# A change to a kernel

A Trainium2 kernel in raw Bass. Each change is traced through the code before it is run; then its result is given, and at the end why.

## The inputs

From the reference program:

~~~python
D_MODEL = 1024
BATCH = 1
SEQ = 2048
DEPTH = 1
D_LRU = D_MODEL // 2
D_CM = D_MODEL - D_LRU
D_MIX = D_LRU + D_CM
LRU_HEADS = 8
LRU_HEAD_DIM = D_LRU // LRU_HEADS
CM_GROUPS = 8
CONV_SHORT = 4
CONV_LONG = 31
LRU_C = 8.0
D_FF = ((8 * D_MODEL + 3 * 256 - 1) // (3 * 256)) * 256
D_IN = 2 * D_LRU + 2 * D_CM
EPS = 1e-6
kernel_name = "hymba_style_rglru_conformer_hybrid"
_drawn_inputs = setup_inputs
def setup_inputs(seed: int = 0) -> dict:
    key = jax.random.key(seed)
    ks = jax.random.split(key, 24)
    f32 = jnp.float32
    def nrm(k, shape, fan_in, scale=1.0):
        return jax.random.normal(k, shape, f32) * (scale * fan_in ** -0.5)
    def gain(k, shape):
        return 1.0 + 0.05 * jax.random.normal(k, shape, f32)
    def bias(k, shape):
        return 0.02 * jax.random.normal(k, shape, f32)
    u = jax.random.uniform(ks[9], (DEPTH, D_LRU), f32, 0.9, 0.999)
    a0 = u ** (1.0 / LRU_C)
    lru_lambda = jnp.log(a0) - jnp.log1p(-a0)
    return {
        "x": jax.random.normal(ks[0], (BATCH, SEQ, D_MODEL), f32),
        "norm_mix": gain(ks[1], (DEPTH, D_MODEL)),
        "w_in": nrm(ks[2], (DEPTH, D_MODEL, D_IN), D_MODEL),
        "conv4_w": nrm(ks[3], (DEPTH, CONV_SHORT, D_LRU), CONV_SHORT),
        "conv4_b": bias(ks[4], (DEPTH, D_LRU)),
        "gate_a_w": nrm(ks[5], (DEPTH, LRU_HEADS, LRU_HEAD_DIM, LRU_HEAD_DIM), LRU_HEAD_DIM),
        "gate_a_b": bias(ks[6], (DEPTH, D_LRU)),
        "gate_x_w": nrm(ks[7], (DEPTH, LRU_HEADS, LRU_HEAD_DIM, LRU_HEAD_DIM), LRU_HEAD_DIM),
        "gate_x_b": bias(ks[8], (DEPTH, D_LRU)),
        "lru_lambda": lru_lambda,
        "dw31_w": nrm(ks[10], (DEPTH, CONV_LONG, D_CM), CONV_LONG),
        "dw31_b": bias(ks[11], (DEPTH, D_CM)),
        "cm_ln_g": gain(ks[12], (DEPTH, D_CM)),
        "cm_ln_b": bias(ks[13], (DEPTH, D_CM)),
        "out_norm_lru": gain(ks[14], (DEPTH, D_LRU)),
        "out_norm_cm": gain(ks[15], (DEPTH, D_CM)),
        "w_out": nrm(ks[16], (DEPTH, D_MIX, D_MODEL), D_MIX, 0.5),
        "norm_ffn": gain(ks[17], (DEPTH, D_MODEL)),
        "w_gate": nrm(ks[18], (DEPTH, D_MODEL, D_FF), D_MODEL),
        "w_up": nrm(ks[19], (DEPTH, D_MODEL, D_FF), D_MODEL),
        "w_down": nrm(ks[20], (DEPTH, D_FF, D_MODEL), D_FF, 0.5),
        "norm_final": gain(ks[21], (D_MODEL,)),
    }
def setup_inputs(seed=0):
    import zlib
    import numpy as np
    out = dict(_drawn_inputs(seed))
    spreads = {}
    factors = {'gate_a_b': 8.0,
     'gate_x_b': 8.0,
     'dw31_b': 4.316,
     'cm_ln_g': 2.988,
     'cm_ln_b': 8.0,
     'out_norm_lru': 4.092,
     'out_norm_cm': 3.473,
     'norm_ffn': 3.088}
    for name, (base, spread) in spreads.items():
        noise = np.random.default_rng([zlib.crc32(name.encode()), seed]).standard_normal(out[name].shape)
        drawn = base * np.exp(spread * noise) if base else spread * noise
        out[name] = __import__('jax').numpy.asarray(drawn.astype(out[name].dtype))
    for name, factor in factors.items():
        out[name] = (out[name] * factor).astype(out[name].dtype)
    return out
~~~

## The kernel

This version passes the check below. Parts that the changes do not touch are left out, as marked.

~~~python
from contextlib import ExitStack
import concourse.bass as bass
from concourse import mybir
ALU = mybir.AluOpType
ACT = mybir.ActivationFunctionType
F32 = mybir.dt.float32
F32R = mybir.dt.float32r
BF16 = mybir.dt.bfloat16
P = 128
TILE = 512
KIB = 1024
EPS = 1e-6
LRU_C = 8.0
SCRATCH = 1024
def hybrid_block(nc, x, norm_mix, w_in, conv4_w, conv4_b, gate_a_w, gate_a_b, gate_x_w, gate_x_b,
                 lru_lambda, dw31_w, dw31_b, cm_ln_g, cm_ln_b, out_norm_lru, out_norm_cm,
                 w_out, norm_ffn, w_gate, w_up, w_down, norm_final, out):
    S, D = x.shape[1], x.shape[2]
    CH = conv4_b.shape[1]
    NJ = CH // P
    KD = D // P
# ... lines 22 to 24 left out
    HALF = 2 * TILE
    NH = S // HALF
    NS = HALF // TILE
    NT = S // P
    TPH = HALF // P
    UNITS = NH * NJ
    PPAIRS = 2 * UNITS
    FI = F // P // 2
    WOQ = KD // 2
# ... lines 34 to 39 left out
    w_out_r = w_out.rearrange("a (k p) n -> p (a k) n", p=P)
    w_gate_r = w_gate.rearrange("a (k p) n -> p (a k) n", p=P)
    w_up_r = w_up.rearrange("a (k p) n -> p (a k) n", p=P)
    w_down_r = w_down.rearrange("a (k p) n -> p (a k) n", p=P)
    R_DW, R_DWB = 0, TAPS31
    R_C4 = R_DWB + 1
    R_C4B = R_C4 + TAPS4
    R_BA, R_BX, R_LAM, R_LNG, R_LNB, R_ONL, R_ONC = range(R_C4B + 1, R_C4B + 8)
# ... lines 48 to 53 stand in the diff
    x2_scr = nc.dram_tensor("x2_scr", [NT, P, D], F32).ap()
    with ExitStack() as ctx:
        base = (nc.sbuf_base + 63) // 64 * 64
        def at(name, shape, dt, offset):
            return nc.alloc_sbuf_tensor_at(name, shape, dt, offset=base + offset)
        def sem(name):
            return ctx.enter_context(nc.semaphore(name))
        h_hi = at("h_hi", [P, KD, HALF], F32R, 0)
        h_lo = at("h_lo", [P, KD, HALF], F32R, 32 * KIB)
        wo_hi = at("wo_hi", [P, KD, D], F32R, 0)
        wo_lo = at("wo_lo", [P, KD, D], F32R, 32 * KIB)
# ... lines 65 to 78 left out
        f_raw = [at(f"f_raw{s}", [P, 2, HALF], F32, o * KIB) for s, o in enumerate((136, 160))]
        f_hi = [at(f"f_hi{s}", [P, 2, HALF], F32R, o * KIB) for s, o in enumerate((120, 0))]
        f_lo = [at(f"f_lo{s}", [P, 2, HALF], F32R, o * KIB) for s, o in enumerate((64, 80))]
        wd_raw = [at(f"wd_raw{s}", [P, 2, D], F32, o * KIB) for s, o in enumerate((184, 208))]
# ... lines 83 to 88 left out
        w_hi = [at(f"w_hi{s}", [P, 2, KD, P], F32R, (64 + 16 * s) * KIB) for s in range(2)]
        w_lo = [at(f"w_lo{s}", [P, 2, KD, P], F32R, (72 + 16 * s) * KIB) for s in range(2)]
# ... lines 91 to 97 left out
        w_raw = [at(f"w_raw{s}", [P, 2, KD, P], F32, (128 + 8 * s) * KIB) for s in range(2)]
        h2t = [at(f"h2t{s}", [P, KD, P], F32, (136 + 4 * s) * KIB) for s in range(2)]
        uw = at("uw", [P, HALF], F32, 144 * KIB)
        su = at("su", [P, HALF], F32, 148 * KIB)
# ... lines 102 to 110 stand in the diff
        glu = [at(f"glu{s}", [P, HALF + 32], F32, 184 * KIB + 4224 * (1 + s)) for s in range(2)]
        row = [at(f"row{n}", [P, D], F32, (168 + 4 * n) * KIB) for n in range(4)]
        nd = [at(f"nd{m}", [P, NJ, TILE], F32, o * KIB) for m, o in enumerate((168, 64, 144, 64))]
        nrs = [at(f"nrs{m}", [P, TILE], F32, o * KIB) for m, o in enumerate((176, 88, 94, 88))]
# ... lines 115 to 143 left out
        ps = [ctx.enter_context(nc.psum_tensor(f"ps{b}", [P, TILE], F32)) for b in range(4)]
        acc = ctx.enter_context(nc.psum_tensor("acc", [P, HALF], F32))
        ps += [acc[:, 0:TILE], acc[:, TILE:HALF]]
        ps += [ctx.enter_context(nc.psum_tensor(f"ps{b}", [P, TILE], F32)) for b in (6, 7)]
        ps = [b[:, :] for b in ps]
# ... lines 149 to 154 left out
        s_part = sem("par_transposed")
        s_parc = sem("par_copied")
# ... lines 157 to 165 left out
        s_aux_done = [sem(f"aux_done{b}") for b in range(2)]
        s_rr = sem("r_ready")
        s_w = [sem(f"w_loaded{s}") for s in range(2)]
        s_whi = sem("w_hi_ready")
# ... lines 170 to 175 stand in the diff
        s_two = sem("two_minus_p_ready")
        s_conv4 = sem("conv4_done")
# ... lines 178 to 191 left out
        s_fin = sem("unit_final")
        s_dst = [sem(f"d_stored{s}") for s in range(2)]
        s_yst = [sem(f"y_stored{s}") for s in range(2)]
# ... lines 195 to 197 left out
        s_dc = sem("centred")
# ... lines 199 to 208 left out
        s_rsts = sem("rms_cm_read")
        s_rms = sem("rms_ready")
        s_yswst = [sem(f"swish_stored{m}") for m in range(S // TILE)]
        s_yl = [sem(f"y_loaded{s}") for s in range(2)]
        s_yhi = sem("y_hi_ready")
        s_ylo = sem("y_lo_ready")
        s_out = [sem(f"out_bank_done{b}") for b in range(4)]
# ... lines 216 to 221 left out
        s_h2st = [sem(f"h2_stored{n}") for n in range(2)]
# ... lines 223 to 229 stand in the diff
        s_mraw = [sem(f"matrix_loaded{b}") for b in range(2)]
# ... lines 231 to 239 left out
        s_fst = [sem(f"f_stored{n}") for n in range(4)]
# ... lines 241 to 248 stand in the diff
        s_wdlo = sem("wd_lo_ready")
# ... lines 250 to 256 left out
        MATS = NH * MH
# ... lines 258 to 269 stand in the diff
        NORM_BETWEEN = (0, 1, 2)
# ... lines 271 to 280 left out
        def aux_g(u, st):
            return (TPH if u < NJ - 1 else NT) + NS * u + st
        FOLDS = [(0, "mean"), (0, "lru"), (0, "var"), (1, "var"), (1, "cm")]
        FOLDS += [(2, "mean"), (2, "var"), (2, "lru"), (3, "mean"), (2, "cm"), (3, "var"), (3, "lru"), (3, "cm")]
# ... lines 285 to 291 stand in the diff
        block = ctx.enter_context(nc.Block())
        @block.sync
        def _(sp_):
            def load_pair_from(q, a, b):
                sp_.dma_start(w_raw[q % 2][:, 0], a).then_inc(s_w[q % 2], 16)
                sp_.dma_start(w_raw[q % 2][:, 1], b).then_inc(s_w[q % 2], 16)
# ... lines 298 to 308 left out
            def store_d(u):
                h, j = divmod(u, NJ)
                sp_.wait_ge(s_conv31, u + 1)
                sp_.dma_start(d_scr[j, :, h * HALF:(h + 1) * HALF], dst[u % 2][:, :]).then_inc(s_dst[u % 2], 16)
            def store_y(u):
                h, j = divmod(u, NJ)
                sp_.wait_ge(s_fin, u + 1)
                sp_.dma_start(y_scr[j, :, h * HALF:(h + 1) * HALF], gel[u % 2][:, :]).then_inc(s_yst[u % 2], 16)
# ... lines 317 to 335 left out
            def load_norm(m):
                cols = slice(m * TILE, (m + 1) * TILE)
                sp_.dma_start(nd[m][:, :, :], d_scr[:, :, cols].rearrange("j p s -> p j s")).then_inc(s_nld[m], 16)
                sp_.dma_start(ny[m][:, :, :], y_scr[:, :, cols].rearrange("j p s -> p j s")).then_inc(s_nld[m], 16)
            def store_swish(m):
                cols = slice(m * TILE, (m + 1) * TILE)
                sp_.wait_ge(s_ysw, NJ * (m + 1))
                sp_.dma_start(d_scr[:, :, cols].rearrange("j p s -> p j s"), nd[m][:, :, :]).then_inc(s_yswst[m], 16)
            def units_stored(n):
# ... lines 345 to 361 stand in the diff
                cols = slice(w * P, (w + 1) * P)
                sp_.dma_start(y_raw[yb(w)][:, 0:NJ], y_scr[:, :, cols].rearrange("j p s -> p j s")).then_inc(s_yl[w % 2], 16)
                sp_.dma_start(y_raw[yb(w)][:, NJ:KD], d_scr[:, :, cols].rearrange("j p s -> p j s")).then_inc(s_yl[w % 2], 16)
            def load_residual(w):
                if w >= 4:
                    sp_.wait_ge(s_x2st[w % 2], 16 * ((w - 4) // 2 + 1))
                sp_.dma_start(row[w % 4][:, :], xr[w]).then_inc(s_xr[w % 4], 16)
# ... lines 369 to 377 left out
            def load_matrix(m, i=None):
# ... lines 379 to 381 left out
                if i is None:
                    cols = [slice(m // 2 % FI * 2 * P + n * P, m // 2 % FI * 2 * P + (n + 1) * P) for n in range(2)]
                else:
                    cols = [bass.ds(i * (2 * P) + n * P, P) for n in range(2)]
                for n, (k, c) in enumerate(((hi, 0), (lo, 0), (hi, 1), (lo, 1))):
                    sp_.dma_start(m_raw[b][:, n], source[:, k, cols[c]]).then_inc(s_mraw[b], 16)
# ... lines 388 to 434 stand in the diff
                        store_swish(m)
# ... lines 436 to 442 stand in the diff
                    sp_.wait_ge(s_rm1, 2)
                    load_norm(3)
                if 1 <= w < NT - 1:
# ... lines 446 to 480 left out
            for h in range(NH):
# ... lines 482 to 494 left out
                with sp_.Fori(QUADS[-1] + 2 if h == 0 else 0, FI - 1) as i:
                    next_matrices(h, i, i)
                    store_f(h, bass.ds(i, 1), i)
                if h + 1 < NH:
                    next_matrices(h, FI - 1, FI - 1)
# ... lines 500 to 517 stand in the diff
                store_f(h, FI - 1, FI - 1)
# ... lines 519 to 528 stand in the diff
# ... lines 529 to 553 left out
        def _(pool):
# ... lines 555 to 611 left out
            def scan_input(u):
                pool.wait_ge(s_root, u + 1)
                pool.wait_ge(s_ic, u + 1)
                g.tensor_tensor(su[:, :], su[:, :], cv[u % 2][:, :], ALU.mult).then_inc(s_sic, 1)
            def fold(m, what):
                into = ny[m] if what == "lru" else nsq[m]
                source = nd[m] if what == "mean" else into
                pool.wait_ge(*{"mean": (s_nld[m], 32), "lru": (s_sqy, m + 1), "var": (s_sq, m + 1),
                               "cm": (s_sq2, m + 1)}[what])
# ... lines 621 to 626 stand in the diff
                    fold(0, "mean")
                if u == N0 + 1:
                    fold(0, "lru")
                    fold(0, "var")
                if 2 * u + 2 < PPAIRS:
                    split_lo(2 * u + 2)
                if u >= 1:
# ... lines 634 to 639 stand in the diff
                pool.wait_ge(s_chi, u + 1)
                g.tensor_tensor(c_lo[:, :], cv[u % 2][:, :], f32(c_hi[:, :]), ALU.subtract).then_inc(s_clo, 1)
                if 2 * u + 3 < PPAIRS:
# ... lines 643 to 669 stand in the diff
                        fold(m, "lru")
                    if w - first == 4:
                        fold(m, "cm")
# ... lines 673 to 738 left out
        def _(act):
            a = nc.scalar
            steps = [0]
            def step(ins):
                steps[0] += 1
                ins.then_inc(s_act, 1)
                act.wait_ge(s_act, steps[0])
# ... lines 746 to 764 left out
            def squares_lru(m):
                act.wait_ge(s_nld[m], 32)
                a.activation(ny[m][:, :, :], ny[m][:, :, :], ACT.Square).then_inc(s_sqy, 1)
            def squares_cm(m):
                act.wait_ge(s_dc, m + 1)
                a.activation(nsq[m][:, :, :], nd[m][:, :, :], ACT.Square).then_inc(s_sq, 1)
# ... lines 771 to 858 left out
            def two_minus(u):
                act.wait_ge(s_p, u + 1)
                a.activation(su[:, :], uw[:, :], ACT.Identity, scale=-1.0, bias=two[:, 0:1]).then_inc(s_two, 1)
            def root(u):
                act.wait_ge(s_q, u + 1)
                a.activation(su[:, :], su[:, :], ACT.Sqrt).then_inc(s_root, 1)
                a.activation(uw[:, :], uw[:, :], ACT.Identity, scale=-1.0, bias=1.0).then_inc(s_a, 1)
            def c_split(u):
                act.wait_ge(s_conv4, u + 1)
# ... lines 868 to 873 stand in the diff
# ... lines 874 to 885 left out
            for u in range(UNITS):
# ... lines 887 to 893 left out
# ... lines 894 to 901 stand in the diff
# ... lines 902 to 904 left out
# ... lines 905 to 911 stand in the diff
# ... lines 912 to 914 left out
                if u == NJ - 1:
# ... lines 916 to 928 stand in the diff
                if u == N0 + 1:
                    norm_std(0, 7)
# ... lines 931 to 970 stand in the diff
                    a.copy(h2t[w % 2][:, 4 * b:4 * b + 4], ps[6 + b].rearrange("p (k s) -> p k s", k=4)
                           ).then_inc(s_h2c, 1)
# ... lines 973 to 979 left out
            def raw_hi(m, b, count):
                act.wait_ge(s_mraw[b], 64 * count)
                a.copy(b_hi[b][:, :, :, :], m_raw[b][:, 0:3]).then_inc(s_mhi, 1)
            def sums_hi(m, b):
                act.wait_ge(s_t, 4 * m + 4)
                a.copy(t_hi[b][:, :, :, :], t_sum[b][:, :, :, :]).then_inc(s_mhi, 1)
# ... lines 986 to 992 stand in the diff
                        squares_lru(m)
                        squares_cm(m)
                    if w - first == 2:
                        norm_std(m, 5)
                    if w - first == 3:
                        norm_rms_lru(m, 5)
# ... lines 999 to 1012 stand in the diff
# ... lines 1013 to 1015 left out
            act.wait_ge(s_out[3], NT)
# ... lines 1017 to 1037 left out
            def copy_p5(m, i, b, first=False):
# ... lines 1039 to 1043 left out
                a.copy(p5s[:, :], BANK_Z).then_inc(s_copy, 1)
            def copy_u2(m, i, b, first=False):
# ... lines 1046 to 1048 left out
                elif not first:
# ... lines 1050 to 1056 stand in the diff
                    act.wait_ge(s_pr[6], m)
# ... lines 1058 to 1083 left out
            def up_block(m, i, first=False, ends=None):
# ... lines 1085 to 1096 left out
                    chunks_hi(0, 0, 1, (s_pr[0], MATS), (s_pr[1], MATS))
# ... lines 1098 to 1107 stand in the diff
            gate_block(0, 0, first=True, starts=0)
# ... lines 1109 to 1140 left out
        def _(dve):
            v = nc.vector
            steps = [0]
            def step(ins):
                steps[0] += 1
                ins.then_inc(s_dve, 1)
                dve.wait_ge(s_dve, steps[0])
# ... lines 1148 to 1206 left out
            def norm_scale(m):
                dve.wait_ge(s_nstd, m + 1)
                step(v.reciprocal(nrs[m][:, :], nrs[m][:, :]))
                dve.wait_ge(s_sq, m + 1)
                v.tensor_tensor(nd[m][:, :, :], nd[m][:, :, :], nrs[m][:, None, :].broadcast_to([P, NJ, TILE]),
                                ALU.mult).then_inc(s_dn, 1)
# ... lines 1213 to 1216 left out
            def scan(u):
# ... lines 1218 to 1223 left out
                v.tensor_tensor_scan(cv[s][:, :], uw[:, :], su[:, :], 0.0 if h == 0 else hl[:, j:j + 1],
                                     ALU.mult, ALU.add).then_inc(s_h, 1)
# ... lines 1226 to 1240 stand in the diff
                if w % 4 == 0:
# ... lines 1242 to 1244 left out
                for group in range(2):
                    for dh in range(2):
                        e = 2 * group + dh
                        cols = slice(dh * TILE, (dh + 1) * TILE)
# ... lines 1249 to 1254 left out
            def conv31(u):
# ... lines 1256 to 1258 left out
                for k in range(TAPS31):
# ... lines 1260 to 1270 left out
                    if u == UNITS - 1 and place == ROW0_AT:
                        norm_rms(0)
# ... lines 1273 to 1280 stand in the diff
                    if k == 0:
                        dve.wait_ge(s_glu, (NS + 1) * (u + 1))
                        if u >= 1:
                            dve.wait_ge(s_conv31, u)
                        ins = v.tensor_scalar(acc[:, :], t[:, 0:HALF], col(j, R_DW), col(j, R_DWB), ALU.mult, ALU.add)
# ... lines 1286 to 1314 left out
            def weight_sum(m, b, n, loaded=None):
# ... lines 1316 to 1321 left out
                in0, in1 = ((raw[:, 3], raw[:, 1]), (raw[:, 2], raw[:, 3]), (raw[:, 2], t[:, 0]),
# ... lines 1323 to 1332 stand in the diff
                    dve.wait_ge(s_gmix, 32)
# ... lines 1334 to 1336 left out
                v.scalar_tensor_tensor(out=hn[w % 2][:, :], in0=row[w % 4][:, :], scalar=rstd[:, w:w + 1],
                                       in1=g_row[:, :], op0=ALU.mult, op1=ALU.mult).then_inc(s_hn, 1)
# ... lines 1339 to 1418 left out
            DOWN = (2, 3, 6, 7, 4, 5, 0, 1)
# ... lines 1420 to 1443 left out
        def _(pe):
            def product(bank, lhs, rhs, chunks, start=True, stop=True, before=None, more=False):
                for n, c in enumerate(chunks):
                    if before:
                        before(c)
                    first, last = start and n == 0, stop and n == len(chunks) - 1
                    pe.matmul(bank, lhs[0](c), rhs[0](c), start=first, stop=False, skip_group_check=more)
                    pe.matmul(bank, lhs[0](c), rhs[1](c), start=False, stop=False, skip_group_check=more)
                    mm = pe.matmul(bank, lhs[1](c), rhs[0](c), start=False, stop=last, skip_group_check=more)
                return mm
# ... lines 1454 to 1473 left out
            def free_aux(b, use):
                turned = sum(aux_x(g) < use for g in range(NT))
                gates = sum(aux_g(u, st) < use for u in range(UNITS) for st in range(NS))
                if turned:
                    pe.wait_ge(s_hlo, 2 * (turned - 1) + b + 1)
                if gates:
                    pe.wait_ge(s_rr if b == 0 else s_ir, gates)
# ... lines 1481 to 1500 left out
            def norm_mean(m, bank):
                norm_rows(m, "mean", bank, s_mean)
# ... lines 1503 to 1516 left out
            def project(q):
# ... lines 1518 to 1523 left out
                def turn(st, e, k):
# ... lines 1525 to 1534 left out
                    if r == 0 and (st, e, k) in TURN_REST:
# ... lines 1536 to 1542 stand in the diff
                    pe.wait_ge(s_gws, 2)
                if u == N0:
                    pe.wait_ge(s_dc, 1)
                if u == N0 + 1:
                    pe.wait_ge(s_rsty, 1)
                    pe.wait_ge(s_nstd, 1)
                if u == N0 + 2:
                    pe.wait_ge(s_rsts, 1)
            def gates_tile(u, st):
                j = u % NJ
                cols = slice(st * TILE, (st + 1) * TILE)
                for e in range(2):
                    free_aux(e, aux_g(u, st))
                    product(ps[6 + e], (lambda c: gw_hi[:, j, e], lambda c: gw_lo[:, j, e]),
                            (lambda c: c_hi[:, cols], lambda c: c_lo[:, cols]), range(1)
                            ).then_inc(s_aux_done[e], 1)
            for u in range(UNITS):
                project(2 * u)
                if u >= 1:
                    gates_ready(u - 1)
                    gates_tile(u - 1, 0)
# ... lines 1564 to 1572 stand in the diff
                    if w:
                        pe.wait_ge(s_h2c, 2 * (w - 1) + b + 1)
                    else:
                        pe.wait_ge(s_nstd if b == 0 else s_rsty, 2)
                    for k in range(4):
# ... lines 1578 to 1585 stand in the diff
                if w == NORM_STEP[2] + 1:
                    pe.wait_ge(s_conv31, UNITS)
# ... lines 1588 to 1601 left out
            for w in range(NT):
                b = yb(w)
                pe.wait_ge(s_ylo, w + 1)
# ... lines 1605 to 1612 stand in the diff
                        if w:
                            pe.wait_ge(s_outf[e], w)
                        product(ps[e],
# ... lines 1616 to 1627 stand in the diff
# ... lines 1628 to 1679 left out
            DOWN = (2, 3, 6, 7, 4, 5, 0, 1)
# ... lines 1681 to 1721 left out
~~~

## The check

Each version is built for the chip and then run in the instruction-level simulator with its race detector on. The run must end, and the outputs must be finite and agree with the reference within bounds. A version can fail by a data race, a semaphore race, a deadlock, NaN or inf, wrong values, a read of memory that it has not written, or a refusal by the build. The simulator fills memory that was never written with NaN and refuses most reads of bytes that still belong to an earlier tile.

## Change 1, to the kernel above

~~~diff
--- before.py
+++ after.py
@@ -48,6 +48,7 @@
     NR = R_ONC + 1
     d_scr = nc.dram_tensor("d_scr", [NJ, P, S], F32).ap()
     y_scr = nc.dram_tensor("y_scr", [NJ, P, S], F32).ap()
+    wo_scr = nc.dram_tensor("wo_scr", [2, KD, P, D], F32).ap()
     h2_scr = nc.dram_tensor("h2_scr", [NH, P, KD, HALF], F32).ap()
     hs_scr = nc.dram_tensor("hs_scr", [4, P, KD // 2, TILE], F32).ap()
     f_scr = nc.dram_tensor("f_scr", [NH, FI, P, 2, HALF], F32).ap()
@@ -102,9 +103,12 @@
         ib = at("ib", [P, HALF], F32, 152 * KIB)
         sg = at("sg", [P, HALF], F32, 156 * KIB)
         dst = [at(f"dst{s}", [P, HALF], F32, (160 + 4 * s) * KIB) for s in range(2)]
-        y_raw = [at(f"y_raw{n}", [P, KD, P], F32, o * KIB) for n, o in enumerate((90, 112, 144, 148))]
-        y_hi = [at(f"y_hi{n}", [P, KD, P], F32R, o * KIB) for n, o in enumerate((104, 120, 152, 160))]
-        y_lo = [at(f"y_lo{n}", [P, KD, P], F32R, o * KIB) for n, o in enumerate((96, 124, 156, 164))]
+        y_raw = [at(f"y_raw{n}", [P, KD, P], F32, o * KIB) for n, o in enumerate((128, 112, 144, 148, 136))]
+        y_hi = [at(f"y_hi{n}", [P, KD, P], F32R, o * KIB) for n, o in enumerate((132, 120, 152, 160, 140))]
+        y_lo = [at(f"y_lo{n}", [P, KD, P], F32R, o * KIB) for n, o in enumerate((200, 124, 156, 164, 156))]
+        wo_raw = at("wo_raw", [P, D], F32, 208 * KIB)
+        wo_low = at("wo_low", [P, D], F32, 208 * KIB)
+        wo_high = at("wo_high", [P, D], F32, 212 * KIB)
         xt = [at(f"xt{s}", [P, D], F32, (168 + 4 * s) * KIB) for s in range(3)]
         gw_raw = at("gw_raw", [P, NJ, 2, P], F32, 180 * KIB)
         xl = at("xl", [P, HALF + 32], F32, 184 * KIB)
@@ -170,6 +174,12 @@
         s_wlo = sem("w_lo_ready")
         s_pair = [sem(f"pair_done{b}") for b in range(4)]
         s_free = [sem(f"pair_free{b}") for b in range(4)]
+        s_wold = sem("w_out_row_loaded")
+        s_wohi = sem("w_out_row_rounded")
+        s_wolo = sem("w_out_row_low")
+        s_wost = sem("w_out_row_stored")
+        s_krow = sem("h_row_last_used")
+        s_wo = [sem(f"w_out_loaded{n}") for n in range(2)]
         s_tap0 = sem("tap0_done")
         s_prod = sem("short_products_ready")
         s_cadd = sem("short_taps_added")
@@ -223,7 +233,7 @@
         s_x2st = [sem(f"x2_stored{n}") for n in range(2)]
         s_a0 = sem("first_half_loaded")
         s_sum0 = sem("first_half_sums")
-        s_ald = [sem(f"a_loaded{n}") for n in range(7)]
+        s_ald = [sem(f"a_loaded{n}") for n in range(3)]
         s_ahi = sem("a_hi_ready")
         s_alo_pool = sem("a_lo_by_pool")
         s_alo_dve = sem("a_lo_by_dve")
@@ -241,8 +251,7 @@
         s_qld = sem("quad_loaded")
         s_qs = sem("quad_summed")
         s_qst = sem("quad_stored")
-        s_fld = [sem(f"f_loaded{n}") for n in range(2)]
-        s_wdld = [sem(f"w_down_loaded{n}") for n in range(2)]
+        s_dld = [sem(f"down_loaded{n}") for n in range(2)]
         s_fhi = sem("f_hi_ready")
         s_flo = sem("f_lo_ready")
         s_wdhi = sem("wd_hi_ready")
@@ -258,12 +267,11 @@
         QUADS = (1, 2, 3, 4)
         N0 = NJ + 1
         SCAN_AT, CENTRE_AT, LATE_AT = 22, 16, 27
-        W_OUT_AT = (12, 14, 17, 19)
-        CENTRE_AT_LAST, ROW0_AT = 16, 24
+        CENTRE_AT_LAST, ROW0_AT, ROW1_AT, SCALE_AT_LAST = 20, 25, 28, 29
         X_NORM_AT = (7, 8, 9, 10, 12, 13, 14, 15)
         X_LO_AT = (9, 10, 11, 12, 14, 15, 16, 17)
-        SCAN_AT_LAST = 11
-        NORM_STEP = {2: 2, 3: 5}
+        SCAN_AT_LAST = 16
+        NORM_STEP = {2: 3, 3: 6}
         TURN_FIRST = {(1, 0, 0): 0, (1, 0, 4): 1, (1, 1, 0): 2, (1, 1, 4): 3}
         TURN_REST = {(0, 0, 1): 4, (0, 0, 5): 5, (0, 1, 1): 6, (0, 1, 5): 7}
         GATES_REST = (0, 0, 5)
@@ -285,7 +293,7 @@
         def folded(m, what):
             return 2 * (FOLDS.index((m, what)) + 1)
         def yb(w):
-            return w % 2 + 2 * (w // TPH)
+            return 4 if w == 1 else w % 2 + 2 * (w // TPH)
         AUX_USES = NT + NS * UNITS
         def w_out_gain(k):
             return col(k % NJ, R_ONL if k < NJ else R_ONC)
@@ -345,17 +353,27 @@
                 for s in range(2):
                     sp_.wait_ge(s_dst[s], 16 * n // 2)
                     sp_.wait_ge(s_yst[s], 16 * n // 2)
-            def load_w_out(n):
-                q = PPAIRS + n
-                sp_.wait_ge(s_wlo, q - 1)
-                for e in range(2):
-                    sp_.dma_start(w_raw[q % 2][:, e].rearrange("p k c -> p (k c)"),
-                                  w_out_r[:, 2 * n + e]).then_inc(s_w[q % 2], 16)
+            def load_out_row(k):
+                if k == 0:
+                    sp_.wait_ge(s_part, 1)
+                else:
+                    sp_.wait_ge(s_wost, 32 * k)
+                sp_.dma_start(wo_raw[:, :], w_out_r[:, k]).then_inc(s_wold, 16)
+            def store_out_row(k):
+                sp_.wait_ge(s_wohi, k + 1)
+                sp_.dma_start(wo_scr[0, k], wo_high[:, :]).then_inc(s_wost, 16)
+                sp_.wait_ge(s_wolo, k + 1)
+                sp_.dma_start(wo_scr[1, k], wo_low[:, :]).then_inc(s_wost, 16)
+            def place_out_row(k):
+                if k < KD - 1:
+                    sp_.wait_ge(s_krow, k + 1)
+                else:
+                    sp_.wait_ge(s_pair[3], PPAIRS)
+                sp_.dma_start(f32(wo_hi[:, k]), wo_scr[0, k]).then_inc(s_wo[k // NJ], 16)
+                sp_.dma_start(f32(wo_lo[:, k]), wo_scr[1, k]).then_inc(s_wo[k // NJ], 16)
             def load_raw(q):
                 if q < PPAIRS:
                     load_pair(q)
-                elif q < PPAIRS + WOQ:
-                    load_w_out(q - PPAIRS)
             def load_y(w):
                 if w >= 2:
                     sp_.wait_ge(s_ylo, w - 1)
@@ -388,47 +406,65 @@
             load_raw(2)
             load_raw(3)
             for u in range(UNITS):
+                if 1 <= u <= NJ:
+                    store_out_row(2 * u - 2)
+                    load_out_row(2 * u - 1)
                 if u == NJ - 1:
                     load_raw(2 * u + 4)
                     for g in range(TPH + 3, NT):
                         load_x(g)
-                    load_raw(2 * u + 5)
                 elif u == UNITS - 1:
+                    store_d(u - 1)
+                    for k in range(KD):
+                        if k == 2:
+                            store_swish(0)
+                        if k == 4:
+                            sp_.wait_ge(s_yswst[0], 16)
+                            load_y(0)
+                            load_y(1)
+                        place_out_row(k)
                     sp_.wait_ge(s_pair[3], PPAIRS)
                     load_norm(1)
-                    store_swish(0)
-                    sp_.wait_ge(s_yswst[0], 16)
-                    load_y(0)
+                    store_y(u - 1)
                 else:
                     load_raw(2 * u + 4)
+                if u == 0:
+                    load_out_row(0)
+                elif u < NJ:
+                    store_out_row(2 * u - 1)
+                    load_out_row(2 * u)
+                elif u == NJ:
+                    store_out_row(2 * u - 1)
+                if u < UNITS - 1:
                     load_raw(2 * u + 5)
                 if u == NJ - 2:
                     for g in range(TPH, TPH + 3):
                         load_x(g)
-                if u >= 1:
+                if 1 <= u < UNITS - 1:
                     store_d(u - 1)
                     store_y(u - 1)
                 if u == NJ:
                     units_stored(NJ)
                     sp_.wait_ge(s_aux_done[1], aux_x(NT - 1) + 1)
                     load_norm(0)
-            load_raw(PPAIRS + 2)
-            load_raw(PPAIRS + 3)
-            sp_.wait_ge(s_aux_done[1], AUX_USES)
-            load_y(1)
             for w in range(3):
                 load_residual(w)
             sp_.wait_ge(s_rm2, 1)
             sp_.dma_start(g_row[:, :], norm_ffn.broadcast_to([P, D])).then_inc(s_gmix, 16)
             load_y(2)
+            sp_.wait_ge(s_conv4, UNITS)
+            load_residual(3)
+            sp_.wait_ge(s_aux_done[1], AUX_USES)
             load_y(3)
             store_d(UNITS - 1)
-            store_y(UNITS - 1)
-            load_residual(3)
-            units_stored(UNITS)
-            load_norm(2)
             store_swish(1)
             sp_.wait_ge(s_yswst[1], 16)
+            load_y(4)
+            load_y(5)
+            store_y(UNITS - 1)
+            units_stored(UNITS)
+            sp_.wait_ge(s_out[3], 2)
+            load_norm(2)
             for w in range(NT):
                 for m, first in NORM_STEP.items():
                     if w == first + 4:
@@ -436,7 +472,9 @@
                         sp_.wait_ge(s_yswst[m], 16)
                         sp_.wait_ge(s_rm2, m + 1)
                         sp_.wait_ge(s_rm1, m + 1)
-                if 2 <= w < NT - 2:
+                if w == TPH - 1:
+                    load_y(w + 1)
+                if 4 <= w < NT - 2 and w != TPH - 2:
                     load_y(w + 2)
                 if w == 3:
                     sp_.wait_ge(s_rm2, 2)
@@ -500,18 +538,20 @@
                     sp_.wait_ge(s_qst, 64 * len(QUADS))
                     for n in range(7):
                         sp_.wait_ge(s_pr[n], MH)
+                        if n >= 3:
+                            sp_.wait_ge(s_ald[n % 3], 16 * (n // 3))
                         source = {0: quarter(1, "A12"), 1: quarter(1, "A11"), 6: quarter(1, "A22")}.get(n)
                         sp_.dma_start(a_raw[n][:, :, :], hs_scr[n - 2] if source is None else source
-                                      ).then_inc(s_ald[n], 16)
+                                      ).then_inc(s_ald[n % 3], 16)
                 else:
                     for n in range(4):
                         sp_.wait_ge(s_fst[n], 16 * FI)
-                    sp_.dma_start(f_raw[0][:, :, :], f_scr[0, 0]).then_inc(s_fld[0], 16)
+                    sp_.dma_start(f_raw[0][:, :, :], f_scr[0, 0]).then_inc(s_dld[0], 16)
                     sp_.wait_ge(s_t, 4 * MATS)
                     sp_.wait_ge(s_mlo, 2 * MATS - 1)
-                    sp_.dma_start(wd_raw[0][:, :, :], w_down_r[:, 0:2]).then_inc(s_wdld[0], 16)
-                    sp_.dma_start(f_raw[1][:, :, :], f_scr[0, 1]).then_inc(s_fld[1], 16)
-                    sp_.dma_start(wd_raw[1][:, :, :], w_down_r[:, 2:4]).then_inc(s_wdld[1], 16)
+                    sp_.dma_start(wd_raw[0][:, :, :], w_down_r[:, 0:2]).then_inc(s_dld[0], 16)
+                    sp_.dma_start(f_raw[1][:, :, :], f_scr[0, 1]).then_inc(s_dld[1], 16)
+                    sp_.dma_start(wd_raw[1][:, :, :], w_down_r[:, 2:4]).then_inc(s_dld[1], 16)
                     sp_.wait_ge(s_pr[6], MATS - 1)
                     for t in range(TPH):
                         sp_.dma_start(x2[0][t][:, :], x2_scr[t]).then_inc(s_x2ld, 16)
@@ -519,10 +559,10 @@
             def next_chunks(h, i, n, at_step):
                 sp_.wait_ge(s_flo, at_step + 1)
                 sp_.dma_start(f_raw[n][:, :, :], f_scr[h, i] if isinstance(i, int)
-                              else f_scr[h, bass.ds(i, 1)].rearrange("a p c s -> (a p) c s")).then_inc(s_fld[n], 16)
+                              else f_scr[h, bass.ds(i, 1)].rearrange("a p c s -> (a p) c s")).then_inc(s_dld[n], 16)
                 sp_.wait_ge(s_wdlo, at_step + 1)
                 sp_.dma_start(wd_raw[n][:, :, :], w_down_r[:, 2 * i:2 * i + 2] if isinstance(i, int)
-                              else w_down_r[:, bass.ds(2 * i, 2)]).then_inc(s_wdld[n], 16)
+                              else w_down_r[:, bass.ds(2 * i, 2)]).then_inc(s_dld[n], 16)
             def load_x2():
                 sp_.wait_ge(s_pr[6], MATS)
                 sp_.wait_ge(s_x2ld, 16 * TPH)
@@ -621,6 +661,13 @@
                 g.tensor_tensor(into[:, 0:2], source[:, 0:2], source[:, 2:4], ALU.add).then_inc(s_fold, 1)
                 pool.wait_ge(s_fold, folded(m, what) - 1)
                 g.tensor_tensor(into[:, 0], into[:, 0], into[:, 1], ALU.add).then_inc(s_fold, 1)
+            def y_lo_part(w):
+                pool.wait_ge(s_yhi, w + 1)
+                g.tensor_tensor(y_lo[yb(w)][:, :, :], y_raw[yb(w)][:, :, :], f32(y_hi[yb(w)][:, :, :]),
+                                ALU.subtract).then_inc(s_ylo, 1)
+            def out_row_lo(k):
+                pool.wait_ge(s_wohi, k + 1)
+                g.tensor_tensor(wo_low[:, :].bitcast(F32R), wo_raw[:, :], wo_high[:, :], ALU.subtract).then_inc(s_wolo, 1)
             gated(0)
             for u in range(UNITS):
                 if u == N0:
@@ -634,6 +681,8 @@
                     gated_input(u - 1)
                     decay(u - 1)
                     decay_square(u - 1)
+                if 1 <= u <= NJ:
+                    out_row_lo(2 * u - 1)
                 short_sums(u)
                 if u >= 1:
                     scan_input(u - 1)
@@ -643,27 +692,26 @@
                     split_lo(2 * u + 3)
                 if u + 1 < UNITS:
                     gated(u + 1)
+                if u < NJ:
+                    out_row_lo(2 * u)
+                if u == UNITS - 1:
+                    y_lo_part(0)
+                    y_lo_part(1)
                 if u >= 1:
                     output(u - 1)
-            def y_lo_part(w):
-                pool.wait_ge(s_yhi, w + 1)
-                g.tensor_tensor(y_lo[yb(w)][:, :, :], y_raw[yb(w)][:, :, :], f32(y_hi[yb(w)][:, :, :]),
-                                ALU.subtract).then_inc(s_ylo, 1)
+            fold(1, "var")
             gated_input(UNITS - 1)
-            pool.wait_ge(s_yst[0], 16 * UNITS // 2)
-            y_lo_part(0)
             decay(UNITS - 1)
             decay_square(UNITS - 1)
-            y_lo_part(1)
+            y_lo_part(2)
             scan_input(UNITS - 1)
-            fold(1, "var")
-            y_lo_part(2)
+            y_lo_part(3)
             output(UNITS - 1)
             fold(1, "cm")
-            for w in range(3, NT):
+            for w in range(4, NT):
                 y_lo_part(w)
                 for m, first in NORM_STEP.items():
-                    if w == {2: 3, 3: 5}[m]:
+                    if w == {2: 4, 3: 6}[m]:
                         fold(m, "mean")
                     if w - first == 2:
                         fold(m, "var")
@@ -868,6 +916,19 @@
                 if u >= 1:
                     act.wait_ge(s_aux_done[1], aux_g(u - 1, NS - 1) + 1)
                 a.copy(c_hi[:, :], cv[u % 2][:, :]).then_inc(s_chi, 1)
+            def out_row_hi(k):
+                act.wait_ge(s_wold, 16 * (k + 1))
+                if k == 0:
+                    act.wait_ge(s_parc, 2)
+                else:
+                    act.wait_ge(s_wost, 32 * k)
+                step(a.activation(wo_raw[:, :], wo_raw[:, :], ACT.Copy, scale=w_out_gain(k)))
+                a.copy(wo_high[:, :].bitcast(F32R), wo_raw[:, :]).then_inc(s_wohi, 1)
+            def y_split(w):
+                act.wait_ge(s_yl[w % 2], 32 * (w // 2 + 1))
+                if w >= 2:
+                    act.wait_ge(s_out[3], w - 1)
+                a.copy(y_hi[yb(w)][:, :, :], y_raw[yb(w)][:, :, :]).then_inc(s_yhi, 1)
             act.wait_ge(s_init, 9)
             for g in range(3):
                 x_std(g)
@@ -894,8 +955,15 @@
                 if u == NJ - 1:
                     for g in range(TPH, TPH + 3):
                         x_std(g)
+                if 1 <= u <= NJ:
+                    out_row_hi(2 * u - 1)
                 if u == N0 + 2:
                     norm_swish(0)
+                if u == UNITS - 1:
+                    two_minus(u - 1)
+                    root(u - 1)
+                    y_split(0)
+                    y_split(1)
                 evacuate(u, 0, False)
                 if u == NJ - 1:
                     x_hi(TPH)
@@ -905,7 +973,7 @@
                     x_hi(TPH + 2)
                     x_hi(TPH + 3)
                     x_std(TPH + 5)
-                if u >= 1:
+                if 1 <= u < UNITS - 1:
                     two_minus(u - 1)
                 evacuate(u, 1, False)
                 short_product(u, 3)
@@ -916,13 +984,15 @@
                     x_hi(TPH + 5)
                     x_std(TPH + 7)
                     x_hi(TPH + 6)
-                if u >= 1:
+                if 1 <= u < UNITS - 1:
                     root(u - 1)
                 if u == NJ - 1:
                     x_hi(TPH + 7)
                 if 2 * u + 3 < PPAIRS:
                     split_hi(2 * u + 3)
                 c_split(u)
+                if u < NJ:
+                    out_row_hi(2 * u)
                 if u == N0:
                     squares_lru(0)
                     squares_cm(0)
@@ -931,40 +1001,18 @@
                     norm_rms_lru(0, 6)
                 if u == N0 + 2:
                     norm_rms_cm(0, 6)
-            def w_out_hi(n):
-                q = PPAIRS + n
-                act.wait_ge(s_w[q % 2], 32 * (q // 2 + 1))
-                if n == 0:
-                    act.wait_ge(s_pair[3], PPAIRS)
-                for e in range(2):
-                    ins = a.activation(wo_hi[:, 2 * n + e], w_raw[q % 2][:, e].rearrange("p k c -> p (k c)"),
-                                       ACT.Copy, scale=w_out_gain(2 * n + e))
-                ins.then_inc(s_whi, 1)
-            def y_split(w):
-                act.wait_ge(s_yl[w % 2], 32 * (w // 2 + 1))
-                if w >= 2:
-                    act.wait_ge(s_out[3], w - 1)
-                a.copy(y_hi[yb(w)][:, :, :], y_raw[yb(w)][:, :, :]).then_inc(s_yhi, 1)
-            w_out_hi(0)
-            w_out_hi(1)
+            squares_lru(1)
+            squares_cm(1)
             gates(UNITS - 1)
-            act.wait_ge(s_fin, UNITS - 1)
-            y_split(0)
             gate_functions(UNITS - 1)
-            w_out_hi(2)
+            y_split(2)
             two_minus(UNITS - 1)
-            w_out_hi(3)
-            squares_lru(1)
-            y_split(1)
-            squares_cm(1)
-            root(UNITS - 1)
-            y_split(2)
             norm_rms_lru(1, 7)
             norm_std(1, 6)
+            y_split(3)
+            root(UNITS - 1)
             def h2_copy(w):
-                if w == 0:
-                    act.wait_ge(s_wlo, PPAIRS + WOQ)
-                elif w >= 2:
+                if w >= 2:
                     act.wait_ge(s_h2st[w % 2], 16 * (w // 2))
                 for b in range(2):
                     act.wait_ge(s_tr[b], w + 1)
@@ -986,7 +1034,7 @@
             for w in range(NT):
                 if w == 1:
                     norm_swish(1)
-                if 2 <= w < NT - 1:
+                if 3 <= w < NT - 1:
                     y_split(w + 1)
                 for m, first in NORM_STEP.items():
                     if w - first == 1:
@@ -999,14 +1047,17 @@
                         norm_swish(m)
                     if w - first == 4:
                         norm_rms_cm(m, 5)
-                if w == 3:
+                if w == NORM_STEP[2] + 1:
                     norm_rms_cm(1, 5)
                 if w == NT - 1:
                     row_std(w)
-                if w >= 1 and w < NT - 1:
+                if 3 <= w < NT - 1:
                     h2_copy(w - 1)
                 if w < NT - 1:
                     row_std(w)
+                if w == 2:
+                    h2_copy(0)
+                    h2_copy(1)
                 if w == LOAD_AT + 3:
                     act.wait_ge(s_a0, 64)
                     a_high(0)
@@ -1050,7 +1101,7 @@
                     act.wait_ge(s_fm, 3 * i - 1)
                 a.copy(u2s[:, :], BANK_X[b]).then_inc(s_copy, 1)
             def second_a_high(n):
-                act.wait_ge(s_ald[n], 16)
+                act.wait_ge(s_ald[n % 3], 16 * (n // 3 + 1))
                 a_high(n)
             def gate_block(m, i, first=False, starts=None):
                 if not first:
@@ -1098,10 +1149,10 @@
                 else:
                     copy_y(m + 1, i + 1, 0)
             def chunks_hi(j, n, count, f_free, wd_free):
-                act.wait_ge(s_fld[n], 16 * count)
+                act.wait_ge(s_dld[n], 32 * count)
                 act.wait_ge(*f_free)
                 a.copy(f_hi[n][:, :, :], f_raw[n][:, :, :]).then_inc(s_fhi, 1)
-                act.wait_ge(s_wdld[n], 16 * count)
+                act.wait_ge(s_dld[n], 32 * count)
                 act.wait_ge(*wd_free)
                 a.copy(wd_hi[n][:, :, :], wd_raw[n][:, :, :]).then_inc(s_wdhi, 1)
             copy_y(0, 0, 0, first=True)
@@ -1226,15 +1277,6 @@
                 if h == 0:
                     dve.wait_ge(s_h, u + 1)
                     v.tensor_copy(hl[:, j:j + 1], cv[s][:, HALF - 1:HALF]).then_inc(s_hl, 1)
-            def w_out_lo(n):
-                q = PPAIRS + n
-                dve.wait_ge(s_whi, q + 1)
-                for e in range(2):
-                    k = 2 * n + e
-                    ins = v.scalar_tensor_tensor(out=wo_lo[:, k], in0=w_raw[q % 2][:, e].rearrange("p k c -> p (k c)"),
-                                                 scalar=w_out_gain(k), in1=f32(wo_hi[:, k]),
-                                                 op0=ALU.mult, op1=ALU.subtract)
-                ins.then_inc(s_wlo, 1)
             def add_row(w):
                 if w == 4:
                     norm_rms(1)
@@ -1273,8 +1315,10 @@
                         add_row(0)
                     if u == UNITS - 1 and place == CENTRE_AT_LAST:
                         norm_centre(1, 6)
-                    if u == UNITS - 1 and place in W_OUT_AT:
-                        w_out_lo(W_OUT_AT.index(place))
+                    if u == UNITS - 1 and place == ROW1_AT:
+                        add_row(1)
+                    if u == UNITS - 1 and place == SCALE_AT_LAST:
+                        norm_scale(1)
                     if place == LATE_AT:
                         if u == N0 + 1:
                             norm_scale(0)
@@ -1323,10 +1367,8 @@
                             (raw[:, 0], t[:, 1]))[n]
                 v.tensor_tensor(into, in0, in1, ALU.subtract).then_inc(s_t, 1)
             for w in range(NT):
-                if w:
+                if w >= 2:
                     add_row(w)
-                if w == 0:
-                    norm_scale(1)
                 dve.wait_ge(s_std2, w + 1)
                 step(v.reciprocal(rstd[:, w:w + 1], rstd[:, w:w + 1]))
                 if w == 0:
@@ -1536,7 +1578,28 @@
                         turn_x(h * TPH + TURN_REST[st, e, k])
                     if r == 2 * NJ - 1 and h + 1 < NH and (st, e, k) in TURN_FIRST:
                         turn_x((h + 1) * TPH + TURN_FIRST[st, e, k])
-                pair(w_hi[q % 2], w_lo[q % 2], h_hi, h_lo, q if q else None, tiles if r == 0 else None, turn)
+                if q == PPAIRS - 1:
+                    last_pair(q)
+                else:
+                    pair(w_hi[q % 2], w_lo[q % 2], h_hi, h_lo, q if q else None, tiles if r == 0 else None, turn)
+            def last_pair(q):
+                whi, wlo = w_hi[q % 2], w_lo[q % 2]
+                for b in range(4):
+                    pe.wait_ge(s_free[b], q)
+                for k in range(KD):
+                    for st in range(NS):
+                        cols = slice(st * TILE, (st + 1) * TILE)
+                        for e in range(2):
+                            if (st, e, k) == (1, 1, 0):
+                                gates_tile(q // 2 - 1, 1)
+                            mm = product(ps[2 * st + e],
+                                         (lambda k: whi[:, e, k], lambda k: wlo[:, e, k]),
+                                         (lambda k: h_hi[:, k, cols], lambda k: h_lo[:, k, cols]),
+                                         [k], start=k == 0, stop=k == KD - 1)
+                            if k == KD - 1:
+                                mm.then_inc(s_pair[2 * st + e], 1)
+                            elif (st, e) == (1, 1):
+                                mm.then_inc(s_krow, 1)
             def gates_ready(u):
                 pe.wait_ge(s_clo, u + 1)
                 if u == 0:
@@ -1564,9 +1627,10 @@
                 project(2 * u + 1)
             pe.wait_ge(s_rr, NS * (UNITS - 1))
             norm_sums_cm(0, 6)
-            gates_ready(UNITS - 1)
-            for st in range(NS):
-                gates_tile(UNITS - 1, st)
+            def last_gates():
+                gates_ready(UNITS - 1)
+                for st in range(NS):
+                    gates_tile(UNITS - 1, st)
             def turn_h2(w):
                 pe.wait_ge(s_hn, w + 1)
                 for b in range(2):
@@ -1578,8 +1642,6 @@
                         c = (4 * b + k) * P
                         mm = pe.transpose(ps[6 + b][:, k * P:(k + 1) * P], hn[w % 2][:, c:c + P], ident[:, :])
                     mm.then_inc(s_tr[b], 1)
-            free_aux(0, AUX_USES)
-            norm_mean(1, 6)
             for b in range(4):
                 pe.wait_ge(s_free[b], PPAIRS)
             def norm_steps(w):
@@ -1605,8 +1667,14 @@
                 for group in range(2):
                     if group:
                         norm_steps(w)
+                    if group and w == 0:
+                        pe.wait_ge(s_rsts, 1)
+                        norm_mean(1, 6)
+                    if group and w == 1:
+                        pe.wait_ge(s_dc, 2)
+                        last_gates()
                     if w == 0:
-                        pe.wait_ge(s_wlo, PPAIRS + WOQ // 2 * (group + 1))
+                        pe.wait_ge(s_wo[group], 2 * 16 * NJ)
                     for dh in range(2):
                         e = 2 * group + dh
                         cols = slice(dh * TILE, (dh + 1) * TILE)
@@ -1616,12 +1684,15 @@
                                 (lambda k: y_hi[b][:, k], lambda k: y_lo[b][:, k]),
                                 (lambda k: wo_hi[:, k, cols], lambda k: wo_lo[:, k, cols]),
                                 range(group * NJ, (group + 1) * NJ)).then_inc(s_out[e], 1)
-                if w == 0:
+                if w == 1:
                     free_aux(1, AUX_USES)
                     norm_sums_lru(1, 7)
-                    pe.wait_ge(s_dc, 2)
+                    free_aux(0, AUX_USES)
                     norm_var(1, 6)
-                if 1 <= w < NT - 1:
+                if w == 3:
+                    turn_h2(0)
+                    turn_h2(1)
+                if 3 <= w < NT - 1:
                     turn_h2(w - 1)
             BANKS = [[ps[4], ps[5], ps[0], ps[5], ps[0], ps[5], ps[5]], [ps[4], ps[1], ps[0], ps[1], ps[0], ps[1], ps[1]]]
             def matrix_product(n, m, i, b, new_half=None, first=False):
~~~

### Trace

1. Hunks in order.
- New DRAM `wo_scr`.
- `y_raw/y_hi/y_lo` gain a fifth slot, and slot 0 moves to 128/132/200 KiB. `wo_raw` and `wo_low` share 208 KiB; `wo_high` is at 212 KiB.
- New semaphores `s_wold, s_wohi, s_wolo, s_wost, s_krow, s_wo`. `s_ald` goes from 7 to 3, and `s_fld`+`s_wdld` become `s_dld`.
- Tap constants, `NORM_STEP` and `yb(1)=4` change.
- Sync: w_out goes row by row through `wo_scr`, then into `wo_hi/wo_lo` over `h_hi/h_lo`. Loads and stores of y, d, norm and residual are reordered.
- Pool: `out_row_lo` is added and `y_lo_part` moves earlier.
- ACT: `out_row_hi` is added, `y_split` moves earlier, `w_out_hi` is removed.
- DVE: `w_out_lo` is removed; row 1 and the scale of tile 1 move into the last conv.
- PE: `last_pair` runs k outermost, `last_gates` moves to w=1, `turn_h2` is delayed to w=3.

2. `s_dld`. Could one f load and one w_down load satisfy the wrong wait? Each slot gets 16+16 per use, and both ACT waits ask for `32 * count`. The next f load waits for `s_flo, at_step + 1`, and that follows `f_hi`, which followed the full 32 × count. No later increment can fill an earlier count. Closed.

3. `s_ald`. Loads n=0,3,6 share semaphore 0. Load 3 is issued after `s_ald[0]>=16` and load 6 after 32. ACT waits for 16, 32, 48. Loads n=1,4 and n=2,5 behave alike. Closed.

4. Row pipeline, first trips (KD=8, NJ=4, UNITS=8).
- At u=0, `load_out_row(0)` is issued. ACT `out_row_hi(0)` waits for `s_wold` 16, scales in place, and writes `wo_high` (`s_wohi`=1). Pool writes `wo_low` over `wo_raw` (`s_wolo`=1), element on element.
- At u=1, sync stores both halves (`s_wost` up to 32), and `load_out_row(1)` waits for 32. ACT also waits for 32 before overwriting `wo_high`. The full total is asked for, so the two DMAs sharing the semaphore do no harm here.
- Middle, u=3: store 4, load 5 (waits 160), store 5, load 6 (waits 192). Consistent.
- Last, u=4: `store_out_row(6)`, then `load_out_row(7)` waits for 32*7 = 224, then under `elif u == NJ` comes `store_out_row(7)`. That waits for `s_wohi>=8` and `s_wolo>=8` and issues two DMAs into `wo_scr[0, 7]` and `wo_scr[1, 7]`, bringing `s_wost` to 256 when complete.

5. Who waits for 256? The waits on `s_wost` are `32 * k` in `load_out_row` and in `out_row_hi`, both with k at most 7, so at most 224. The semaphore is new in this change, so unchanged left-out lines cannot name it. The reader is `place_out_row(7)` at u=7:
`sp_.dma_start(f32(wo_hi[:, k]), wo_scr[0, k])`, preceded by `sp_.wait_ge(s_pair[3], PPAIRS)`.
That orders PE's use of `h_hi` row 7. It is not a wait on `s_wost`, the semaphore of the write of `wo_scr[0, 7]`.

6. Could another chain order it? The stores read `wo_high` and `wo_low` after `s_wohi` and `s_wolo`. Those show that the source was computed, not that the DMA landed. Later sync waits (`s_dst`, `s_yst`, `s_yswst`) belong to other transfers, and `s_aux_done` and `s_krow` to PE. Could the common sync queue order it? The Trainium skill's page "DMA: Bandwidth & Descriptors" says that a DMA reading what an earlier one wrote may see stale data even on the same engine and queue, and that the wait on the completion semaphore is the only ordering available. Its completion section adds that one transfer's full count says nothing about another's engines. So the write and the read of `wo_scr[:, 7]` are unordered. Rows 0 to 6 are covered: the wait for 224 precedes every `place_out_row` on sync. The suspicion stands for row 7.

7. The time gap is large (u=4 to u=7), so the bytes are probably present in practice and values would look right. A race detector judges ordering, and none exists.

8. `last_pair`. Four accumulation groups interleave by k in banks 0–3, one group per bank. `start=k == 0` sets only the first matmul of each, and `stop` comes at k=7. `gates_tile` in between uses banks 6/7. `s_krow` rises after (st,e)=(1,1) for k=0..6, the last read of `h_hi[:, k]` and `h_lo[:, k]`, so `place_out_row(k)` is ordered for SBUF. The wait for `s_wlo` of this pair would lie in the left-out start of `project`; no finding rests on it.

9. `s_wo`: each group receives 4 rows × 2 × 16 = 128, and PE waits for `2 * 16 * NJ` = 128. Closed.

10. Possible cycle at u=7. ACT runs `two_minus(6)`, `root(6)`, `y_split(0)`, which waits for `load_y(0)` at k==4 on sync. Sync needs `s_krow>=4`, from PE's `last_pair`, whose banks need the evacuations of pair 14, not of pair 15. Pool's `decay_square(6)` stands ahead of `short_sums(7)`, so `root(6)` can proceed. `store_swish(0)` needs `norm_swish(0)`, which is ahead on ACT. No cycle in the printed lines.

11. Tail. ACT's `squares_cm(1)` needs `s_dc` 2, so DVE's tap 20, so PE's `norm_mean(1, 6)` at w=0. PE needs `load_norm(1)`, issued ahead of `store_y(6)`. `h2_copy(0)` on ACT at w=2 needs PE at w=3, whose `s_outf>=3` comes from `add_row(2)`, ahead of `hn` for w=2. Rows 0..3 of y are split before the loop. This closes too.

12. Slots. `y_raw[0]` (128) and `y_raw[4]` (136) lie on `w_raw0/1`, whose last splits precede the last pair if `project` waits for them. `h2t` over slot 4 is written only after `s_tr`, behind PE's w=1. Occupants at 200 and 208 KiB are partly left out, so they carry no verdict.

13. Weighing. The certain fault is the missing completion wait between `store_out_row(7)` and `place_out_row(7)` on DRAM `wo_scr[:, 7]`, present on every schedule. Semaphore counts and dependency order otherwise close where visible. The forecast is a data race report on `wo_scr`.

Verdict before the run: it fails with a data race (chance of passing: 8 in 100).

### Result

The version passed the check. It also gave the right result on a Trainium2 chip.

## Why change 1 passed

A near version deadlocked:

~~~text
DeadlockException: Deadlock detected!
simulate(): machine quiescent with 65 timeline(s) still parked — deadlock:
  core 0 I-1506: parked on SemWait { wait: SyncWait { sync_type: semaphore, id: 176, ant_name: Some("squares2_ready"), wait_mode: sem_ge_imm, wait_value: Some(2), wait_reg: None }, receive_overhead_ns: 35 }
  core 0 I-2556: parked on SemWait { wait: SyncWait { sync_type: semaphore, id: 179, ant_name: Some("rms_lru_done"), wait_mode: sem_ge_imm, wait_value: Some(2), wait_reg: None }, receive_overhead_ns: 8 }
[cut]
~~~

From that version to this one (the hunks that bear on the fault; 8 others are left out):

~~~diff
--- before.py
+++ after.py
@@ -268,9 +268,9 @@
         N0 = NJ + 1
         SCAN_AT, CENTRE_AT, LATE_AT = 22, 16, 27
-        CENTRE_AT_LAST, ROW0_AT = 28, 25
+        CENTRE_AT_LAST, ROW0_AT, ROW1_AT, SCALE_AT_LAST = 20, 25, 28, 29
         X_NORM_AT = (7, 8, 9, 10, 12, 13, 14, 15)
         X_LO_AT = (9, 10, 11, 12, 14, 15, 16, 17)
-        SCAN_AT_LAST = 19
-        NORM_STEP = {2: 2, 3: 5}
+        SCAN_AT_LAST = 16
+        NORM_STEP = {2: 3, 3: 6}
         TURN_FIRST = {(1, 0, 0): 0, (1, 0, 4): 1, (1, 1, 0): 2, (1, 1, 4): 3}
         TURN_REST = {(0, 0, 1): 4, (0, 0, 5): 5, (0, 1, 1): 6, (0, 1, 5): 7}
@@ -1306,4 +1316,8 @@
                     if u == UNITS - 1 and place == CENTRE_AT_LAST:
                         norm_centre(1, 6)
+                    if u == UNITS - 1 and place == ROW1_AT:
+                        add_row(1)
+                    if u == UNITS - 1 and place == SCALE_AT_LAST:
+                        norm_scale(1)
                     if place == LATE_AT:
                         if u == N0 + 1:
@@ -1354,8 +1368,6 @@
                 v.tensor_tensor(into, in0, in1, ALU.subtract).then_inc(s_t, 1)
             for w in range(NT):
-                if w:
+                if w >= 2:
                     add_row(w)
-                if w == 0:
-                    norm_scale(1)
                 dve.wait_ge(s_std2, w + 1)
                 step(v.reciprocal(rstd[:, w:w + 1], rstd[:, w:w + 1]))
@@ -1671,11 +1685,13 @@
                                 (lambda k: wo_hi[:, k, cols], lambda k: wo_lo[:, k, cols]),
                                 range(group * NJ, (group + 1) * NJ)).then_inc(s_out[e], 1)
-                if w == 2:
+                if w == 1:
                     free_aux(1, AUX_USES)
                     norm_sums_lru(1, 7)
-                    pe.wait_ge(s_dc, 2)
+                    free_aux(0, AUX_USES)
                     norm_var(1, 6)
+                if w == 3:
                     turn_h2(0)
-                if 2 <= w < NT - 1:
+                    turn_h2(1)
+                if 3 <= w < NT - 1:
                     turn_h2(w - 1)
             BANKS = [[ps[4], ps[5], ps[0], ps[5], ps[0], ps[5], ps[5]], [ps[4], ps[1], ps[0], ps[1], ps[0], ps[1], ps[1]]]
~~~

The easiest place to break is the order of `norm_var(1, 6)`, `add_row(1)` and `norm_scale(1)`.

In the near version PE reached `norm_var(1, 6)` only after the products of w=2, and those wait for `s_outf[e]` >= 2. The second count comes from `add_row(1)`. There DVE ran `norm_scale(1)` at w=0, ahead of `add_row(1)`, and it waits for `s_nstd` >= 2, which needs the variance. That is a cycle. The message likely shows a follower, Pool's `fold(1, "cm")` waiting for "squares2_ready" 2, and a wait for "rms_lru_done" 2. It does not print the cycle.

Now `norm_var(1, 6)` stands under `if w == 1:`, where the products ask `s_outf` for no more than 1, the count from `add_row(0)`. `ROW1_AT` 28 also precedes `SCALE_AT_LAST` 29.

Row 7 of `wo_scr` is ordered too. Sync issues `store_swish(0)` later and runs `sp_.wait_ge(s_yswst[0], 16)` before `place_out_row(7)`. Both access patterns of each DMA start with 128 partitions, so k = 16. The Trainium skill's DMA page says that each engine's semaphore increment lands only after every earlier write from that engine. The full 16 therefore covers both row 7 stores.

The trace in hindsight. Step 6 went wrong. Step 5 rightly found no wait on `s_wost` of 256, but that does not settle the ordering. Step 6 dismissed `s_yswst` as one of those that "belong to other transfers" and said one transfer's full count says nothing about another's engines. The skill page says that of a later k = 1 DMA after a k = 16 one; here both have k = 16, and both are on the sync queue. The printed `store_swish(0)` at k == 2 and the wait at k == 4 close row 7. On that basis step 7 said that no ordering exists, which is false, and step 13 called the race certain.

The page's warning about two DMAs on one engine concerns a second issued without a wait on such a completion.

Step 11 visited the tail but never traced `norm_scale(1)` back through `s_nstd` to `norm_var(1, 6)` and `s_outf`, where the near version hung. The other recounted numbers, 224, 256 and 128, hold.

To carry over. When a DMA's own semaphore is not waited on, check for a later DMA on the same queue whose full count is waited on and whose k covers the same engines. When work moves between queues, follow each wait back through the increments queued ahead of it.
